# A change to a kernel

A Trainium2 kernel in Tile. Each change is traced through the code before it is run; then its result is given, and at the end why.

## The inputs

From the reference program:

~~~python
D_MODEL = 1024
BATCH = 1
SEQ = 512
DEPTH = 2
N_MIXERS = 3
ROPE_THETA = 500000.0
NORM_EPS = 1e-6
BLOCK = 128
NEG_INF = -1e30
SWA_HEADS = 16
SWA_KV_HEADS = 4
SWA_HEAD_DIM = D_MODEL // SWA_HEADS
SWA_GROUP = SWA_HEADS // SWA_KV_HEADS
SWA_WINDOW = 128
SWA_ROT = SWA_HEAD_DIM // 4
RWKV_HEAD_DIM = 64
RWKV_HEADS = D_MODEL // RWKV_HEAD_DIM
RWKV_DECAY_LORA = 64
RWKV_A_LORA = 64
RWKV_GATE_LORA = 160
RWKV_GN_EPS = 64e-5
MLA_HEADS = 16
MLA_NOPE = 64
MLA_ROPE = 32
MLA_V = 64
MLA_Q_LORA = 384
MLA_KV_LORA = 256
FFN_DIM = 2816
CONV_WIDTH = 3
F32 = jnp.float32
DEPTH_2 = 1
N_MEM = 256
A_HEADS = 4
A_HEAD_DIM = 64
A_V_DIM = 2 * A_HEAD_DIM
B_GROUPS = ((128, 1), (512, 4), (2048, 16))
B_HEADS_PER_GROUP = 4
B_HEAD_DIM = 128
C_HEADS = 4
C_HEAD_DIM = 128
N_BRANCHES = 3
BRANCH_WIDTH = 512
D_FF = -(-8 * D_MODEL // (3 * 256)) * 256
Q_BLOCK = 128
EPS = 1e-6
ALIBI_MAX_BIAS = 8.0
A_QK_COLS = A_HEADS * 2 * A_HEAD_DIM
A_V_COLS = A_HEADS * A_V_DIM
D_IN = sum(IN_SIZES)
def setup_inputs(seed=0):
    out = dict(first_inputs(seed))
    for name, value in second_inputs(seed + 1).items():
        if name != "x":
            out[name + "_2"] = value
    return out
def setup_inputs(seed=0):
    import zlib
    import numpy as np
    out = dict(_drawn_inputs(seed))
    spreads = {}
    factors = {'swa_q_gain': 6.419,
     'swa_k_gain': 5.587,
     'swa_sinks': 8.0,
     'rwkv_w1': 4.434,
     'rwkv_w2': 4.402,
     'rwkv_lnx_b': 7.229,
     'norm_mix_2': 4.928,
     'b_gate_2': 8.0,
     'a_q_norm_2': 8.0,
     'a_k_norm_2': 8.0,
     'a_lambda_q2_2': 44.368,
     'a_lambda_k2_2': 200.0,
     'a_subln_2': 29.43,
     'b_q_norm_2': 8.0,
     'b_k_norm_2': 8.0,
     'mem_norm_2': 8.0,
     'c_q_norm_2': 8.0,
     'c_k_norm_2': 8.0,
     'norm_ffn_2': 5.373}
    for name, (base, spread) in spreads.items():
        noise = np.random.default_rng([zlib.crc32(name.encode()), seed]).standard_normal(out[name].shape)
        drawn = base * np.exp(spread * noise) if base else spread * noise
        out[name] = __import__('jax').numpy.asarray(drawn.astype(out[name].dtype))
    for name, factor in factors.items():
        out[name] = (out[name] * factor).astype(out[name].dtype)
    return out
~~~

## The kernel

This version passes the check below. Parts that the changes do not touch are left out, as marked.

~~~python
from contextlib import ExitStack, contextmanager
import concourse.bass as bass
import concourse.tile as tile
import numpy as np
from concourse import mybir
F32 = mybir.dt.float32
F32R = mybir.dt.float32r
AF = mybir.ActivationFunctionType
ALU = mybir.AluOpType
AX = mybir.AxisListType
PSUM = bass.MemoryType.PSUM
P = 128
T = 512
D = 1024
KB = D // P
NT = T // P
FF = 2816
FB = FF // P
EPS = 1e-6
class Builder:
    def __init__(self, tc, ctx, ap, blocks=33):
        self.tc, self.nc, self.ap = tc, tc.nc, ap
        self.dp = ctx.enter_context(tc.tile_pool(name="drm", bufs=1, space=bass.MemoryType.DRAM))
        self.bp = ctx.enter_context(tc.tile_pool(name="blk", bufs=blocks))
        self.cp = ctx.enter_context(tc.tile_pool(name="cst", bufs=1))
        self.flip, self.dram, self.mem = 0, {}, None
    def blk(self, dt=F32, shape=None):
        return self.bp.tile(shape or [P, T], dt, name="b", tag="b")
    @contextmanager
    def phase(self, name, blocks, weights=True, **banks):
        self.nph = blocks
        with ExitStack() as st:
            def pool(tag, **kw):
                return st.enter_context(self.tc.tile_pool(name=name + tag, bufs=1, reuse_waits="tile", **kw))
            if weights:
                self.wp = pool("w")
            self.ph = pool("")
            if banks:
                st.enter_context(self.psum(name, **banks))
            yield
    @contextmanager
    def psum(self, name, **banks):
        self.banks = banks
        with self.tc.tile_pool(name=name + "p", bufs=1, reuse_waits="tile", space=PSUM) as self.pp:
            yield
    def pb(self, dt=F32):
        return self.ph.tile([P, T], dt, name="pb", tag="pb", bufs=self.nph)
    def lin(self):
        return self.bank("lin")
    def bank(self, tag):
        return self.pp.tile([P, T], F32, name=tag, tag=tag, bufs=self.banks[tag])
    def acc(self):
        return self.bank("acc")
    def att(self):
        return self.bank("att")
    def po(self):
        return self.bank("po")
    def sml(self, n, tag="s", bufs=None, dt=F32):
        return self.ph.tile([P, n], dt, name=tag, tag=f"{tag}{n}", bufs=bufs or 4)
    def const(self, name, dt=F32, pool=None):
        shape = list(self.ap[name].shape)
        t = (pool or self.cp).tile(shape, dt, name=name, tag=name)
        self.nc.sync.dma_start(out=t, in_=self.ap[name])
        return t
    def weights(self, src):
        nc = self.nc
        n = src.shape[-1]
        raw = self.wp.tile([P, 1024], F32, name="raw", tag="raw", bufs=4)
        nc.sync.dma_start(out=raw[:, :n], in_=src)
        wh = self.wp.tile([P, 1024], F32R, name="wh", tag="wh", bufs=2)
        wl = self.wp.tile([P, 1024], F32R, name="wl", tag="wl", bufs=2)
        nc.scalar.activation(wh[:, :n], raw[:, :n], AF.Copy)
        nc.vector.tensor_tensor(out=wl[:, :n], in0=raw[:, :n], in1=wh[:, :n].bitcast(F32), op=ALU.subtract)
        return wh, wl
    def split(self, src, h=None, l=None):
        nc = self.nc
        if h is None:
            h, l = self.blk(F32R), self.blk(F32R)
        nc.scalar.activation(h, src, AF.Copy)
        nc.vector.tensor_tensor(out=l, in0=src, in1=h.bitcast(F32), op=ALU.subtract)
        return h, l
    def mm3(self, ps, wh, wl, xh, xl, start, stop, shared=False):
        mm = self.nc.tensor.matmul
        mm(ps, lhsT=wh, rhs=xh, start=start, stop=False, skip_group_check=shared)
        mm(ps, lhsT=wh, rhs=xl, start=False, stop=False, skip_group_check=shared)
        mm(ps, lhsT=wl, rhs=xh, start=False, stop=stop, skip_group_check=shared)
    @staticmethod
    def end(steps):
        while True:
            try:
                next(steps)
            except StopIteration as stop:
                return stop.value
    def lin_block(self, src, hs, nt=T):
        return self.end(self.block_steps(src, hs, nt))
    def block_steps(self, src, hs, nt=T):
        kb = len(hs)
        ps = self.lin()
        for k0 in range(0, kb, 8):
            k1 = min(kb, k0 + 8)
            wh, wl = self.weights(src[:, k0 * P:k1 * P])
            for k in range(k0, k1):
                c = slice((k - k0) * P, (k - k0 + 1) * P)
                self.mm3(ps[:, :nt], wh[:, c], wl[:, c], hs[k][0], hs[k][1], k == 0, k == kb - 1)
                if k % 4 == 3:
                    yield
        return ps
    def lin_tok(self, src, hs, cols, nt=NT, t0=0):
        return self.end(self.tok_steps(src, hs, cols, nt, t0))
    def tok_steps(self, src, hs, cols, nt=NT, t0=0):
# ... lines 111 to 114 left out
        ps = [banks[t // per][:, t % per * cols:(t % per + 1) * cols] for t in range(nt)]
        for k0 in range(0, kb, step):
            k1 = min(kb, k0 + step)
            wh, wl = self.weights(src[:, k0 * cols:k1 * cols])
            for k in range(k0, k1):
                c = slice((k - k0) * cols, (k - k0 + 1) * cols)
                for t in range(nt):
                    s = slice((t0 + t) * P, (t0 + t + 1) * P)
                    self.mm3(ps[t], hs[k][0][:, s], hs[k][1][:, s], wh[:, c], wl[:, c], k == 0 and t % per == 0,
                             k == kb - 1, True)
                if k % 2:
                    yield
        return ps
    class Norm:
        def __init__(self, b, gain, parts=True):
            self.b, self.gain, self.hs, self.sum, self.parts = b, gain, [], None, parts
        def feed(self, x):
            b, nc = self.b, self.b.nc
            if self.parts:
# ... lines 134 to 137 left out
                nc.vector.scalar_tensor_tensor(out=l, in0=x, scalar=g, in1=h.bitcast(F32), op0=ALU.mult,
                                               op1=ALU.subtract)
                self.hs.append((h, l))
            sq = b.blk()
            nc.scalar.activation(sq, x, AF.Square)
# ... lines 143 to 148 left out
        def rows(self):
            b, nc = self.b, self.b.nc
            ps = b.acc()
            nc.tensor.matmul(ps, lhsT=b.ones, rhs=self.sum, start=True, stop=True)
            return b.rsqrt(ps, 1.0 / D, b.eps, b.blk())
        def cols(self):
            b, nc = self.b, self.b.nc
            ps = b.acc()
            for t in range(NT):
                nc.tensor.matmul(ps[:, t:t + 1], lhsT=self.sum[:, t * P:(t + 1) * P], rhs=b.ones[:, 0:1],
                                 start=True, stop=True)
            return b.rsqrt(ps[:, :NT], 1.0 / D, b.eps, b.sml(NT, "rc", 2))
    def rsqrt(self, src, scale, bias, out):
        self.nc.scalar.activation(out, src, AF.Ln, scale=scale, bias=bias)
        self.nc.scalar.activation(out, out, AF.Exp, scale=-0.5)
        return out
    def log_exp(self):
        self.tc.keep_in_program_order(self.nc.scalar.preload_act_table_set("natural_log_exp_and_others"))
    def evac(self, out, in_):
        self.flip ^= 1
        if self.flip:
            self.nc.scalar.activation(out, in_, AF.Copy)
        else:
            self.nc.vector.tensor_copy(out, in_)
    def setup(self):
        nc = self.nc
        self.ident = self.const("c_ident")
        self.ones = self.cp.tile([P, P], F32, name="ones", tag="ones")
        nc.vector.memset(self.ones, 1.0)
        self.epst = self.cp.tile([P, 1], F32, name="epst", tag="epst")
# ... lines 179 to 181 left out
        self.x = []
        for n in range(KB):
            t = self.blk()
            nc.sync.dma_start(out=t, in_=self.ap["xT"][:, n * T:(n + 1) * T])
            self.x.append(t)
    def v(self, name):
        o, n = VEC[name]
        return self.vec[:, o:o + n]
    def swa(self, norm):
        nc, ap = self.nc, self.ap
        self.log_exp()
        mask = self.const("c_swa_mask", pool=self.ph)
        rope = self.const("c_swa_rope", pool=self.ph)
        gain = self.const("r_swa", pool=self.ph)
        gq = self.ph.tile([P, 64], F32, name="gq", tag="gq")
# ... lines 197 to 199 left out
        nsink = self.ph.tile([P, 16], F32, name="nsink", tag="nsink")
        nc.vector.tensor_scalar(nsink, sinks, -1.0, None, op0=ALU.mult)
        kT = [self.ph.tile([P, 4, T], F32R, name=f"swa_k{i}", tag=f"swa_k{i}") for i in range(2)]
        vt = [self.ph.tile([P, 256], F32, name="v", tag="v", bufs=4) for _ in range(NT)]
        def begin(ps, t):
            raw = self.pb()
            nc.scalar.activation(raw[:, :256], ps, AF.Copy, scale=rc[:, t:t + 1])
            sq = self.pb()
            nc.scalar.activation(sq[:, :256], raw[:, :256], AF.Square)
            ss = self.sml(4, "ss", 6)
            nc.vector.tensor_reduce(ss, sq[:, :256].rearrange("p (h d) -> p h d", d=64), axis=AX.X, op=ALU.add)
            self.rsqrt(ss, 1.0 / 64, self.eps, ss)
            return raw, ss
        def heads(raw, ss, t, g):
# ... lines 214 to 225 left out
            return n3
        def keys(t, raw, ss):
            kn = heads(raw, ss, t, gk)[:, :, None, :].to_broadcast([P, 4, 2, 64])
            kd = [self.pb(F32R).rearrange("p (h two d) -> p h two d", two=2, d=64) for _ in range(2)]
            nc.scalar.activation(kd[0], kn, AF.Copy)
            nc.vector.tensor_tensor(out=kd[1], in0=kn, in1=kd[0].bitcast(F32), op=ALU.subtract)
            for i in range(2):
                ps = self.acc()
                for j in range(4):
                    nc.tensor.transpose(ps[:, j * P:(j + 1) * P], kd[i][:, j].rearrange("p two d -> p (two d)").bitcast(F32),
                                        self.ident)
                self.evac(kT[i][:, :, t * P:(t + 1) * P], ps.rearrange("p (h t) -> p h t", t=P))
        qT = {}
        def queries(g, t, raw, ss):
            qn = heads(raw, ss, t, gq)
            q = self.pb(F32R)
            q4 = q.rearrange("p (h two d) -> p h two d", two=2, d=64)
            nc.scalar.activation(q4[:, :, 0], qn, AF.Copy)
            nc.vector.tensor_tensor(out=q4[:, :, 1], in0=qn, in1=q4[:, :, 0].bitcast(F32), op=ALU.subtract)
            return g, t, q
        def stack(g, t, q):
            ps = self.acc()
            for j in range(4):
                nc.tensor.transpose(ps[:, j * P:(j + 1) * P], q[:, j * P:(j + 1) * P].bitcast(F32), self.ident)
            qT[g, t] = self.blk(F32R)
            self.evac(qT[g, t], ps)
        groups = [(i, kvh) for kvh in range(4) for i in range(NT)]
        def window(i):
            lo, hi = max(0, i - 1), min(NT, i + 2)
            return lo, hi - lo
        def scores(i, kvh):
            lo, nb = window(i)
            res = []
            for j in range(4):
                ps = self.att()
                for m in range(2):
                    nc.tensor.matmul(ps[:, :nb * P], lhsT=qT[kvh, i][:, j * P:(j + 1) * P],
                                     rhs=kT[m][:, kvh, lo * P:(lo + nb) * P], start=m == 0, stop=m == 1)
                res.append(ps)
            return res
        def softmax(i, kvh, ps):
# ... lines 267 to 271 left out
            for j in range(4):
                s = self.pb() if kvh < 2 else self.blk()
                nc.vector.tensor_tensor_reduce(out=s[:, :w], in0=ps[j][:, :w], in1=mk, scale=1.0, scalar=-3e38,
                                               op0=ALU.add, op1=ALU.max, accum_out=mx[:, j:j + 1])
                sc.append(s)
            neg = self.sml(4, "ng", 6)
            nc.vector.scalar_tensor_tensor(out=neg, in0=mx, scalar=-1.0, in1=nsink[:, 4 * kvh:4 * kvh + 4],
# ... lines 279 to 283 left out
            for j in range(4):
                nc.scalar.activation(sc[j][:, :w], sc[j][:, :w], AF.Exp, bias=neg[:, j:j + 1],
                                     accum_out=sm[:, j:j + 1])
            nc.vector.tensor_tensor(out=den, in0=den, in1=sm, op=ALU.add)
            nc.vector.reciprocal(den, den)
            return sc, den
        def turn(i, kvh, sc, den):
            lo, nb = window(i)
            pts = []
            for kb in range(nb):
                ps = self.acc()
                for j in range(4):
                    nc.tensor.transpose(ps[:, j * P:(j + 1) * P], sc[j][:, kb * P:(kb + 1) * P], self.ident)
                pt = self.pb()
                self.evac(pt, ps)
                pts.append(pt)
            return pts, den
        def values(i, kvh, pts, den):
# ... lines 302 to 313 left out
        def finish(i, kvh, ot):
            if i == 0:
                oT.extend((self.pb(F32R), self.pb(F32R)) for _ in range(2))
            ps = self.acc()
            for j in range(2):
                nc.tensor.transpose(ps[:, j * P:(j + 1) * P], ot[:, j * P:(j + 1) * P], self.ident)
            for j in range(2):
                h, l = oT[2 * kvh + j]
                c = slice(i * P, (i + 1) * P)
                nc.scalar.activation(h[:, c], ps[:, j * P:(j + 1) * P], AF.Copy)
                nc.vector.tensor_tensor(out=l[:, c], in0=ps[:, j * P:(j + 1) * P], in1=h[:, c].bitcast(F32),
                                        op=ALU.subtract)
        oT = []
        def project(part):
            nonlocal rc
            ps = yield from self.tok_steps(ap["swa_w"][part], norm.hs, 256)
            if part == 4:
                rc = norm.cols()
            if part == 5:
                for t in range(NT):
                    nc.scalar.activation(vt[t], ps[t], AF.Copy, scale=rc[:, t:t + 1])
            else:
                todo[part] = [(t, *begin(ps[t], t)) for t in range(NT)]
        def run(steps):
            for _ in steps:
                pass
        todo, rc = {}, None
        with self.psum("swa1", lin=2, att=3, acc=3):
            run(project(4))
            steps = project(5)
            for t in todo[4]:
                keys(*t)
                next(steps, None)
            run(steps)
            run(project(0))
            steps = project(1)
            for t in todo[0]:
                stack(*queries(0, *t))
                next(steps, None)
# ... lines 353 to 355 left out
            for n in range(len(groups) + stages[-1][0]):
# ... lines 357 to 364 left out
                if last:
                    stack(*last)
                last = queries(g + 1, *todo[g + 1][i]) if g < 3 else None
                for back, stage in stages:
                    m = n - back
# ... lines 370 to 374 left out
        return oT
    def project(self, src, hs, norm, perm=False):
        def order(t):
            return t.rearrange("p (i r) -> p r i", r=4) if perm else t
        for n in range(KB):
            ps = self.lin_block(src[n], hs)
            x = self.blk()
            self.nc.vector.tensor_tensor(out=x.rearrange("p (r i) -> p r i", r=4) if perm else x, in0=order(self.x[n]),
                                         in1=order(ps), op=ALU.add)
            self.x[n] = x
            if norm is not None:
                norm.feed(x)
    def rwkv_front(self, norm):
        nc, ap = self.nc, self.ap
        C = 64
        NC = T // C
        self.log_exp()
        rb = norm.rows()
        bones = self.const("c_rw_bones", pool=self.ph)
        rst = self.const("c_rw_rst", pool=self.ph)
        oka = self.ph.tile([P, KB], F32, name="oka", tag="oka")
        ka = self.v("k_a")
        nc.vector.tensor_scalar(oka, ka, -1.0, 1.0, op0=ALU.mult, op1=ALU.add)
        g = self.v("norm_tok1")
        mu = self.v("mu")
        hp, xx = [], []
        def mix(i, get=self.pb):
            hs = []
            for n in range(KB):
                if len(hp) == n:
                    h = self.ph.tile([P, T + 2], F32, name="h", tag="h", bufs=KB)
                    nc.gpsimd.memset(h[:, 0:1], 0.0)
                    nc.gpsimd.memset(h[:, T + 1:T + 2], 0.0)
                    nc.vector.scalar_tensor_tensor(out=h[:, 1:T + 1], in0=self.x[n], scalar=g[:, n:n + 1], in1=rb,
                                                   op0=ALU.mult, op1=ALU.mult)
                    s = self.ph.tile([P, T], F32, name="xx", tag="xx", bufs=KB)
                    nc.vector.tensor_tensor(out=s, in0=h[:, 0:T], in1=h[:, 2:T + 2], op=ALU.add)
                    nc.vector.scalar_tensor_tensor(out=s, in0=s, scalar=0.5, in1=h[:, 1:T + 1], op0=ALU.mult,
                                                   op1=ALU.subtract)
                    self.spill("x", n, self.x[n])
                    hp.append(h)
                    xx.append(s)
                m = self.blk()
                nc.vector.scalar_tensor_tensor(out=m, in0=xx[n], scalar=mu[:, i * KB + n:i * KB + n + 1],
                                               in1=hp[n][:, 1:T + 1], op0=ALU.mult, op1=ALU.add)
                hs.append(self.split(m, get(F32R), get(F32R)))
            return hs
        def block(name, p, hs, keep=True):
            t = self.blk()
            self.evac(t, self.lin_block(ap[f"rw_{name}"][p], hs))
            if keep:
                self.spill(name, p, t)
            return t
        def padded():
            return self.ph.tile([P, NC, C + 1], F32, name="cp", tag="cp", bufs=3)
        for _ in self.mem or self.memory():
            pass
        hs = mix(0)
        self.x = [None] * KB
        def first(i, name, j, func):
            ps = self.lin_block(ap[f"rw_{name}1"][j], low[i])
            if func is not None:
                t = self.blk()
                nc.scalar.activation(t, ps, func)
                ps = t
            return self.split(ps)
        low = {1: mix(1), 4: mix(4, self.blk)}
        for p in (0, 1, 2):
            block("r", p, hs)
        zw = first(1, "w", 0, AF.Tanh)
        low[5] = mix(5)
        for p in (3, 4):
            block("r", p, hs)
        sg = [first(5, "g", j, AF.Sigmoid) for j in range(2)]
        hk = mix(2)
        za = first(4, "a", 0, None)
        for p in (5, 6, 7):
            block("r", p, hs)
        hv = mix(3)
        def low_rank(p):
            col = slice(p, p + 1)
            a = []
            for d in range(2):
                wh, wl = self.weights(ap["rw_l2"][d][p])
                for i, (n, z) in enumerate((("w", zw), ("a", za))):
                    ps = self.lin()
                    self.mm3(ps, wh[:, i * P:(i + 1) * P], wl[:, i * P:(i + 1) * P], z[0], z[1], True, True)
                    bias = self.v(n + "0")[:, d * KB + p:d * KB + p + 1]
                    if i:
                        a.append(self.blk())
                        nc.scalar.activation(a[d], ps, AF.Sigmoid, bias=bias)
                    else:
                        t, cp = padded(), padded()
                        nc.vector.memset(t[:, :, 0:1], 0.0)
                        nc.scalar.activation(t[:, :, 1:], ps.rearrange("p (c t) -> p c t", t=C), AF.Sigmoid, bias=bias)
                        nc.vector.tensor_tensor_scan(out=cp.rearrange("p c t -> p (c t)"), data0=rst,
                                                     data1=t.rearrange("p c t -> p (c t)"), initial=0.0,
                                                     op0=ALU.mult, op1=ALU.add)
                        if d:
                            nc.vector.tensor_tensor(out=t, in0=cp[:, :, C:].to_broadcast([P, NC, C + 1]), in1=cp,
                                                    op=ALU.subtract)
                            cp = t
                        self.spill(f"c{d}", p, cp.rearrange("p c t -> p (c t)"))
            t = self.blk()
            self.evac(t, self.lin_block(ap["rw_g2"][p], sg))
            self.spill("g", p, t)
            k = block("k", p, hk, False)
            sq = self.blk()
            nc.scalar.activation(sq, k, AF.Square, scale=self.v("k_k")[:, col])
            ps = self.acc()
            nc.tensor.matmul(ps, lhsT=bones, rhs=sq, start=True, stop=True)
            nc.vector.tensor_scalar(sq, ps, 1e-24, None, op0=ALU.max)
            return k, sq, a
        def keys(p, k, sq, a):
            col = slice(p, p + 1)
            self.rsqrt(sq, 1.0, 0.0, sq)
            kk = self.blk()
            nc.vector.scalar_tensor_tensor(out=kk, in0=k, scalar=self.v("k_k")[:, col], in1=sq, op0=ALU.mult,
                                           op1=ALU.mult)
            self.spill("kk", p, kk)
            for d in range(2):
                b = self.blk()
                nc.vector.tensor_tensor(out=b, in0=kk, in1=a[d], op=ALU.mult)
                self.spill(f"b{d}", p, b)
                nc.scalar.activation(a[d], a[d], AF.Identity, scale=ka[:, col], bias=oka[:, col])
                nc.vector.tensor_tensor(out=a[d], in0=a[d], in1=k, op=ALU.mult)
                self.spill(f"k{d}", p, a[d])
            r = self.fetch("r", p)
            nc.vector.tensor_tensor(out=sq, in0=a[0], in1=a[1], op=ALU.add)
            nc.vector.scalar_tensor_tensor(out=r, in0=r, scalar=self.v("r_k")[:, col], in1=sq, op0=ALU.mult,
                                           op1=ALU.mult)
            ps = self.acc()
            nc.tensor.matmul(ps, lhsT=bones, rhs=r, start=True, stop=True)
            t = block("v", p, hv)
            nc.vector.tensor_tensor(out=r, in0=t, in1=ps, op=ALU.mult)
            self.spill("bonus", p, r)
        todo = []
        for p in range(0, KB, 2):
            done, todo = todo, [(n, *low_rank(n)) for n in (p, p + 1)]
            self.log_exp()
            for t in done:
                keys(*t)
        for t in todo:
            keys(*t)
    def spill(self, name, p, t):
        if name not in self.dram:
            self.dram[name] = self.dp.tile([KB, P, t.shape[-1]], F32, name=f"{name}d")
        self.nc.sync.dma_start(out=self.dram[name][p], in_=t)
    def fetch(self, name, p, t=None):
        t = self.blk() if t is None else t
        self.nc.sync.dma_start(out=t, in_=self.dram[name][p])
        return t
    def rwkv_scan(self):
        nc, ap = self.nc, self.ap
        C = 64
        NC = T // C
        CD = float(np.exp(-0.5))
        masks = self.const("c_rw_mask", pool=self.ph)
        bones = self.const("c_rw_bones", pool=self.ph)
        cent = self.const("c_rw_cent", pool=self.ph)
        gne = self.ph.tile([P, 1], F32, name="gne", tag="gne")
        nc.vector.memset(gne, 64e-5)
        self.log_exp()
        def c3(t):
            return t.rearrange("p (c t) -> p c t", t=C)
        def lane():
            return self.ph.tile([P, 32, 32], F32, name="lane", tag="lane", bufs=3)
        def prepare(p, q, at):
            kk, r = self.fetch("kk", p), self.fetch("r", p)
            res = []
            for d in range(2):
                e = self.ph.tile([P, NC, C + 1], F32, name="cp", tag="cp", bufs=3)
                self.fetch(f"c{d}", p, e.rearrange("p c t -> p (c t)"))
                b, k = (self.fetch(f"{n}{d}", p) for n in "bk")
                ei, ee = (e[:, :, 1:], e[:, :, :C]) if d == 0 else (e[:, :, :C], e[:, :, 1:])
                iv = self.pb()
                nc.scalar.activation(c3(iv), ei, AF.Exp, scale=CD)
                nc.scalar.activation(e, e, AF.Exp, scale=-CD)
                dc = self.ph.tile([P, NC], F32, name="dc", tag="dc", bufs=8)
                nc.vector.tensor_copy(dc, e[:, :, C if d == 0 else 0])
                ar = [self.pb(), self.pb()]
                bk = [self.pb(), self.pb()]
                ro, ao = (0, C) if d == 0 else (C, 0)
                def put(tiles, off, i0, i1, scalar=None):
                    for h in range(2):
                        o = tiles[h].rearrange("p (c x) -> p c x", x=2 * C)[:, :, off:off + C]
                        s = slice(h * 4, h * 4 + 4)
                        if scalar is None:
                            nc.vector.tensor_tensor(out=o, in0=i0[:, s], in1=i1[:, s], op=ALU.mult)
                        else:
                            nc.vector.scalar_tensor_tensor(out=o, in0=i0[:, s], scalar=scalar, in1=i1[:, s],
                                                           op0=ALU.mult, op1=ALU.mult)
# ... lines 567 to 570 left out
                for h in range(2):
                    ps = [self.acc() for j in range(2)]
                    for c in range(4):
                        s = slice(c * P, (c + 1) * P)
                        for j in range(2):
                            nc.tensor.matmul(ps[j][:, s], lhsT=bk[h][64 * j:64 * j + 64, s],
                                             rhs=ar[h][64 * j:64 * j + 64, s], start=True, stop=True)
                    for j in range(2):
                        nc.vector.tensor_tensor(
# ... lines 580 to 583 left out
                for h in range(2):
# ... lines 585 to 589 left out
                    nc.scalar.activation(t, ps, AF.Copy)
                    bt.append(t)
                res.append([ar, bt, None, dc])
            return res
        def values(res, v):
            uvs = [[], []]
            for h in range(2):
# ... lines 597 to 603 left out
                for d in range(2):
# ... lines 605 to 607 left out
                    nc.scalar.activation(t[vo:vo + C, :], ps[vo:vo + C, :], AF.Copy)
                    uvs[d].append(t)
            for d in range(2):
                res[d][2] = uvs[d]
        def invert(at):
            quads = [(1, 0), (1, 32), (0, 64), (0, 96)]
            lo, hi = slice(0, 64), slice(64, 128)
            X = lane()
# ... lines 616 to 618 left out
            L = lane()
            nc.vector.transpose(out=L[hi], in_=X[hi].rearrange("p m t -> p t m"))
            nc.vector.transpose(out=L[lo].rearrange("p i j -> p j i"), in_=X[lo].rearrange("p m t -> p t m"))
            X = lane()
            nc.vector.tensor_copy(X, L)
            nc.vector.memset(X.rearrange("p i j -> p (i j)")[:, 0:1024:33], 1.0)
            for j in range(1, 31):
                n = 31 - j
                tmp = self.ph.tile([P, 256], F32, name="tmp", tag="tmp", bufs=2)[:, :n * j].rearrange("p (n j) -> p n j", j=j)
# ... lines 628 to 635 left out
            E = lane()
# ... lines 637 to 640 left out
            for h in range(2):
                ps = self.bank("chn")
                for m in range(16):
                    for d in range(2):
                        a, b = spec[d]
                        nc.tensor.matmul(ps[b:b + 32, m * 32:(m + 1) * 32], lhsT=at[d][h][a:a + 32, m, b:b + 32],
                                         rhs=et[a:a + 32, h * 16 + m, :], start=True, stop=True)
                for d in range(2):
                    b = spec[d][1]
                    nc.scalar.activation(q[b:b + 32, h * 16:h * 16 + 16, :],
                                         ps[b:b + 32].rearrange("p (m x) -> p m x", x=32), AF.Copy)
            for h in range(2):
                ps = self.bank("chn")
                for m in range(16):
                    for d in range(2):
                        a, b = spec[d]
                        nc.tensor.matmul(ps[a:a + 32, m * 32:(m + 1) * 32], lhsT=q[b:b + 32, h * 16 + m, :],
                                         rhs=E[b:b + 32, h * 16 + m, :], start=True, stop=True)
                for d in range(2):
                    a, b = spec[d]
# ... lines 661 to 664 left out
        def chain(g, prep, at):
            st, ys = {}, []
            for q in range(2):
                values(prep[q], self.fetch("v", 2 * g + q))
                ys.append(self.bank("yt"))
                for d in range(2):
                    s = self.ph.tile([P, P], F32, name="st", tag="st", bufs=8)
# ... lines 672 to 674 left out
            rows = [(slice(0, C), slice(C, P)), (slice(C, P), slice(0, C))]
            def mm(out, lhsT, rhs, start=False):
                nc.tensor.matmul(out, lhsT=lhsT, rhs=rhs, start=start, stop=True, skip_group_check=True)
            def copy(q, out, in_, scale=None):
                if q == 0:
                    nc.scalar.activation(out, in_, AF.Copy, scale=1.0 if scale is None else scale)
                elif scale is None:
                    nc.vector.tensor_copy(out, in_)
                else:
                    nc.vector.tensor_scalar(out, in_, scale, None, op0=ALU.mult)
            def before(step, q):
                b = self.bank("chn")
                ops = []
                for d in range(2):
                    ar, bt, uv, dc = prep[q][d]
                    c = step if d == 0 else NC - 1 - step
                    h, c4 = c // 4, c % 4
                    ops.append((ar[h][:, c4 * P:c4 * P + P], bt[h][:, c4 * P:c4 * P + P],
                                uv[h][:, c4 * P:c4 * P + P], dc[:, c:c + 1], st[q, d],
                                [at[d][h][:, (q * 2 + j) * 4 + c4] for j in range(2)],
# ... lines 695 to 700 left out
            for step in range(NC):
                last = step == NC - 1
                nxt = []
                for q in range(2):
# ... lines 705 to 711 left out
                    w = self.ph.tile([P, P], F32, name="w", tag="w", bufs=4)
# ... lines 713 to 721 left out
                    if not last:
# ... lines 723 to 725 left out
                        for ar, bt, uv, dc, s, m, y, n, rr, aa in ops:
                            copy(q, s, n, dc)
                        nxt.append(before(step + 1, q))
                    for d, (ar, bt, uv, dc, s, m, y, n, rr, aa) in enumerate(ops):
                        for j in range(2):
# ... lines 731 to 733 left out
        def finish(p, y):
            col = slice(p, p + 1)
            g, v = self.fetch("g", p), self.fetch("bonus", p)
            yt, sq = self.blk(), self.blk()
            nc.scalar.activation(yt, y, AF.Copy)
            ps = self.acc()
            nc.tensor.matmul(ps, lhsT=cent, rhs=yt, start=True, stop=True)
            nc.scalar.activation(yt, ps, AF.Copy)
            nc.scalar.activation(sq, yt, AF.Square)
            ps = self.acc()
            nc.tensor.matmul(ps, lhsT=bones, rhs=sq, start=True, stop=True)
            self.rsqrt(ps, 1.0 / 64, gne, sq)
            nc.vector.tensor_tensor(out=yt, in0=yt, in1=sq, op=ALU.mult)
            nc.scalar.activation(yt, yt, AF.Identity, scale=self.v("lnx_w")[:, col], bias=self.v("lnx_b")[:, col])
            nc.vector.tensor_tensor(out=yt, in0=yt, in1=v, op=ALU.add)
            nc.vector.tensor_tensor(out=yt, in0=yt, in1=g, op=ALU.mult)
            self.spill("z", p, yt)
        ats, prep = {}, {}
        def ready(g, q):
            if q == 0:
                ats[g] = [[self.ph.tile([P, 16, P], F32, name="at", tag="at", bufs=8) for h in range(2)]
                          for d in range(2)]
            prep[g, q] = prepare(2 * g + q, q, ats[g])
# ... lines 757 to 767 left out
    def rwkv_out(self, norm):
        zs = [self.split(self.fetch("z", n), self.pb(F32R), self.pb(F32R)) for n in range(KB)]
        self.x = [self.fetch("x", n) for n in range(KB)]
        self.project(self.ap["rw_o"], zs, norm)
    def conv_ffn(self, i, norm):
        nc, ap = self.nc, self.ap
        self.log_exp()
        rb = norm.rows()
        gs = []
        cw = self.v(f"conv{i}")
        def conv(ps, n):
            u = self.ph.tile([P, T + 2], F32, name="u", tag="u", bufs=3)
            nc.gpsimd.memset(u[:, 0:1], 0.0)
            nc.gpsimd.memset(u[:, T + 1:T + 2], 0.0)
            nc.vector.tensor_tensor(out=u[:, 1:T + 1], in0=ps, in1=rb, op=ALU.mult)
            a = self.blk()
            o = 4 * n
            nc.scalar.activation(a, u[:, 0:T], AF.Identity, scale=cw[:, o:o + 1], bias=cw[:, o + 3:o + 4])
            for s in (1, 2):
                nc.vector.scalar_tensor_tensor(out=a, in0=u[:, s:s + T], scalar=cw[:, o + s:o + s + 1], in1=a,
                                               op0=ALU.mult, op1=ALU.add)
            return a
        for n in range(FB):
            ga = conv(self.lin_block(ap[f"ffn_up{i}"][n], norm.hs), n)
            va = conv(self.lin_block(ap[f"ffn_up{i}"][FB + n], norm.hs), FB + n)
            nc.scalar.activation(ga, ga, AF.Silu)
            nc.vector.tensor_tensor(out=va, in0=va, in1=ga, op=ALU.mult)
            gs.append(self.split(va, self.pb(F32R), self.pb(F32R)))
        return gs
    def head_norm(self, ps, rows, ones, dim, gain, out, n=T):
        self.norm_end(*self.norm_begin(ps, rows, n), ones, dim, gain, out, n)
        return out
    def norm_begin(self, ps, rows, n=T):
        nc = self.nc
        raw = self.blk()
        nc.vector.tensor_tensor(out=raw[:, :n], in0=ps, in1=rows[:, :n], op=ALU.mult)
        sq = self.blk()
        nc.scalar.activation(sq[:, :n], raw[:, :n], AF.Square)
        return raw, sq
    def norm_end(self, raw, sq, ones, dim, gain, out, n=T):
        nc = self.nc
        p2 = self.acc()
        nc.tensor.matmul(p2[:, :n], lhsT=ones, rhs=sq[:, :n], start=True, stop=True)
        self.rsqrt(p2[:, :n], 1.0 / dim, self.eps, sq[:, :n])
        halves = [(out, slice(0, P))] if not isinstance(out, list) else list(zip(out, (slice(0, 64), slice(64, P))))
        for t, c in halves:
            nc.vector.scalar_tensor_tensor(out=t[c], in0=raw[c, :n], scalar=gain[c], in1=sq[c, :n], op0=ALU.mult,
                                           op1=ALU.mult)
    def memory(self):
        nc, ap = self.nc, self.ap
        N = 256
        g = self.v("mem_norm")
        hs, total = [], None
        for n in range(0, KB, 2):
            raw = self.blk()
            nc.sync.dma_start(out=raw, in_=ap["memT"][:, n * N:(n + 2) * N])
# ... lines 824 to 830 left out
            for j in range(2):
                c = slice(j * N, (j + 1) * N)
                nc.scalar.activation(h[:, c], raw[:, c], AF.Copy, scale=g[:, n + j:n + j + 1])
                nc.vector.scalar_tensor_tensor(out=l[:, c], in0=raw[:, c], scalar=g[:, n + j:n + j + 1],
                                               in1=h[:, c].bitcast(F32), op0=ALU.mult, op1=ALU.subtract)
                hs.append((h[:, c], l[:, c]))
        ps = self.acc()
        for j in range(2):
# ... lines 839 to 841 left out
        ps = self.acc()
# ... lines 843 to 846 left out
        cols = self.rsqrt(ps[:, :2], 1.0 / D, self.eps, self.cp.tile([P, 2], F32, name="mcols", tag="mcols"))
        yield
        for h in range(4):
            ps = self.lin_block(ap["mem_k"][h], hs, N)
            if h % 2 == 0:
                k = self.blk()
# ... lines 853 to 888 left out
    def turn(self, parts):
        res = []
        for b0 in range(0, len(parts), 4):
            ps = self.acc()
            some = parts[b0:b0 + 4]
            for j, p in enumerate(some):
                self.nc.tensor.transpose(ps[:, j * P:(j + 1) * P], p, self.ident)
            t = self.pb()
            self.evac(t[:, :len(some) * P], ps[:, :len(some) * P])
            res += [t[:, j * P:(j + 1) * P] for j in range(len(some))]
        return res
    def weigh(self, pts, vs):
        ps = self.acc()[:, :P]
        for b, (p, v) in enumerate(zip(pts, vs)):
            self.nc.tensor.matmul(ps, lhsT=p, rhs=v, start=b == 0, stop=b == len(vs) - 1)
        return ps
    def pipeline(self, units, stages, beside, per):
        got = {}
        for n in range(len(units) + stages[-1][0]):
            for back, stage in stages:
                m = n - back
                if 0 <= m < len(units):
                    got[m] = stage(*units[m], *(got.pop(m, None) or ()))
            for _ in range(per):
                next(beside, None)
    def mixers(self, norm):
# ... lines 915 to 917 left out
        hs = norm.hs
        bones = self.const("c_rw_bones", pool=self.ph)
        row = self.const("r_b2", pool=self.ph)
        gq = self.ph.tile([P, 3], F32, name="gq2", tag="gq2")
# ... lines 922 to 924 left out
        lam = self.ph.tile([P, 4], F32, name="lam", tag="lam")
        junk = self.ph.tile([P, 64], F32, name="junk", tag="junk")
# ... lines 927 to 934 left out
        sub = self.ph.tile([P, 1], F32, name="sub", tag="sub")
# ... lines 936 to 938 left out
        def some():
            return [self.pb() for _ in range(4)]
        def project(outs, name, n0, ones, dim, gain):
            last = None
            for n, out in enumerate(outs):
                ps = yield from self.block_steps(ap[name][n0 + n], hs)
                raw, sq = self.norm_begin(ps, rows)
                if last:
                    self.norm_end(*last)
                last = raw, sq, ones, dim, gain, out
            yield
            self.norm_end(*last)
        def emit(g, o, r, gain=None):
            ps = self.acc()
            for h in range(4):
                nc.tensor.transpose(ps[:, h * P:(h + 1) * P], o[:, h * P:(h + 1) * P], self.ident)
            for h in range(4):
                nc.scalar.activation(outs[g][h][:, r * P:(r + 1) * P], ps[:, h * P:(h + 1) * P], AF.Copy,
                                     scale=1.0 if gain is None else gain)
        def b4(t):
            return t[:, :, None].to_broadcast([P, 4, P])
        def h4(t):
            return t.rearrange("p (h d) -> p h d", d=P)
        def token_major(o, r, h, pts, den, vs):
            nc.scalar.activation(o[r][:, h * P:(h + 1) * P], self.weigh(pts, vs), AF.Copy, scale=den)
# ... lines 964 to 970 left out
        def first():
            yield from project(aq, "w_aq", 0, bones, 64, gq[:, 0:1])
            yield from project(ak, "w_ak", 0, bones, 64, self.v("a_k"))
            for c in range(2):
                v = yield from self.tok_steps(ap["w_av"][c], hs, 256)
                for t in range(NT):
                    nc.scalar.activation(av[t][:, c * 256:(c + 1) * 256], v[t], AF.Copy, scale=cols[:, t:t + 1])
        def scores_c(r, h):
            ps = self.att()
            nc.tensor.matmul(ps[:, :256], lhsT=cq[h][:, r * P:(r + 1) * P],
                             rhs=ck[h // 2][:, h % 2 * 256:h % 2 * 256 + 256], start=True, stop=True)
            p = self.pb()
            den = self.softmax([(ps[:, :256], None, p[:, :256])])
            nc.vector.reciprocal(den, den)
            return p, den
        def turn_c(r, h, p, den):
            return self.turn([p[:, 0:P], p[:, P:2 * P]]), den
        def values_c(r, h, pts, den):
            if h == 0:
                o[r] = self.pb()
            token_major(o, r, h, pts, den, [cv[t][:, h * P:h * P + P] for t in range(2)])
            return ()
        def emit_c(r, h):
            if h == 3:
                emit(2, o.pop(r), r)
# ... lines 996 to 999 left out
        def windows(h, w):
            q, k, vs = w[h] = [[self.pb() for _ in range(n)] for n in (3, 3, 4)]
            yield from project(q, "w_bq", 3 * h, self.ones, 128, gq[:, 1:2])
            yield from project(k, "w_bk", 3 * h, self.ones, 128, self.v("b_k"))
            for t2 in range(2):
                v = yield from self.tok_steps(ap["w_bv"][h], hs, 384, 2, 2 * t2)
                for t in range(2):
                    nc.scalar.activation(vs[2 * t2 + t][:, :384], v[t], AF.Copy, scale=cols[:, 2 * t2 + t:2 * t2 + t + 1])
        def scores_a(r, h):
            bias = self.pb()
            nc.sync.dma_start(out=bias, in_=ap["c_a_bias"][r, h])
            pr, sums = [], []
            for c in range(2):
                ps = self.att()
                nc.tensor.matmul(ps, lhsT=aq[h][c][:, r * P:(r + 1) * P], rhs=ak[h], start=True, stop=True)
                p = self.pb()
                sums.append(self.softmax([(ps, bias, p)]))
                pr.append(p)
            return pr, sums
        def turn_a(r, h, pr, sums):
            den, f = self.sml(1, "dn", 6), self.sml(1, "f", 4)
            nc.vector.reciprocal(den, sums[0])
            nc.vector.reciprocal(f, sums[1])
            nc.vector.tensor_tensor(out=f, in0=f, in1=sums[0], op=ALU.mult)
            nc.vector.tensor_tensor(out=f, in0=f, in1=nlam, op=ALU.mult)
            nc.vector.scalar_tensor_tensor(out=pr[0], in0=pr[1], scalar=f, in1=pr[0], op0=ALU.mult, op1=ALU.add)
            return self.turn([pr[0][:, j * P:(j + 1) * P] for j in range(4)]), den
        def values_a(r, h, pts, den):
            if h == 0:
                o[r] = self.pb()
            token_major(o, r, h, pts, den, [av[t][:, h * P:(h + 1) * P] for t in range(NT)])
            if h == 3:
                sq = self.pb()
                nc.scalar.activation(sq, o[r], AF.Square)
                ss = self.sml(4, "sb", 3)
                nc.vector.tensor_reduce(ss, h4(sq), axis=AX.X, op=ALU.add)
                self.rsqrt(ss, 1.0 / P, self.eps, ss)
                nc.vector.tensor_tensor(out=h4(o[r]), in0=h4(o[r]), in1=b4(ss), op=ALU.mult)
            return ()
        def emit_a(r, h):
            if h == 3:
                emit(0, o.pop(r), r, sub[:, 0:1])
# ... lines 1042 to 1061 left out
        def turn_b(h, r, e0, e1, den):
            return self.turn([e0[:, j * P:(j + 1) * P] for j in range(4)] + [e1[:, 0:P], e1[:, P:2 * P]]), den
        def values_b(h, r, pts, den):
            vs = w[h][2]
            o = self.ph.tile([P, P], F32, name="bo", tag="bo", bufs=3)
            ps = self.weigh(pts, [vs[t][:, 0:P] for t in range(NT)] + [vs[r][:, P:2 * P], vs[r][:, 2 * P:3 * P]])
            nc.scalar.activation(o, ps, AF.Copy, scale=den)
            return (o,)
        def emit_b(h, r, o):
            ps = self.acc()
            nc.tensor.transpose(ps[:, :P], o, self.ident)
            self.evac(outs[1][h][:, r * P:(r + 1) * P], ps[:, :P])
# ... lines 1074 to 1122 left out
VEC = {}
def _pack_fm(w):
    k, n = w.shape
    return np.ascontiguousarray(w.reshape(k // P, P, n // P, P).transpose(2, 1, 0, 3).reshape(n // P, P, k))
def _pack_tok(w, cols):
    k, n = w.shape
    return np.ascontiguousarray(w.reshape(k // P, P, n // cols, cols).transpose(2, 1, 0, 3).reshape(n // cols, P, -1))
def _fm(v):
    return v.reshape(-1, P).T
def _pack(inp):
# ... lines 1133 to 1137 left out
    def add(name, arr):
        VEC[name] = (sum(x.shape[1] for x in vec), arr.shape[1])
        vec.append(arr)
# ... lines 1141 to 1172 left out
    o["c_rw_rst"] = np.tile((np.arange(T // 64 * 65) % 65 != 0).astype(np.float32)[None], (P, 1))
    for n in ("mem_norm", "norm_mix", "norm_ffn", "b_gate"):
        add(n, _fm(a[n + "_2"][0]))
    for n in ("a_q", "a_k"):
        add(n, _fm(np.tile(a[n + "_norm_2"][0], 2)))
# ... lines 1178 to 1186 left out
    def by_head(w):
        return w.reshape(D, 3, 4, P).transpose(0, 2, 1, 3).reshape(D, -1)
# ... lines 1189 to 1191 left out
    o["r_b2"] = np.tile(np.concatenate([a[f"a_lambda_{n}_2"][0] for n in ("q1", "k1", "q2", "k2")])[None], (P, 1))
# ... lines 1193 to 1206 left out
    bias = np.empty((4, 4, P, 768), np.float32)
# ... lines 1208 to 1217 left out
    o["r_swa"] = np.tile(r[None], (P, 1))
# ... lines 1219 to 1229 left out
    def gain(i):
        names = {"f": "norm_ch0", "g": "norm_ch1", "b": "norm_mix", "h": "norm_ffn", "a": "norm_tok0", "r": "norm_tok1"}
        if i >= len(stages):
            return None
        return b.Norm(b, b.v(names[stages[i]]), parts=stages[i] != "r")
# ... lines 1235 to 1272 left out
def kernel(**inputs):
# ... lines 1274 to 1277 left out
    ap = {k: nc.dram_tensor(f"in_{k}", v.shape, F32, kind="ExternalInput").ap() for k, v in arrays.items()}
    out = nc.dram_tensor("out_x", (P, KB * T), F32, kind="ExternalOutput").ap()
# ... lines 1280 to 1286 left out
~~~

## The check

Each version is built for the chip and then run in the instruction-level simulator with its race detector on. The run must end, and the outputs must be finite and agree with the reference within bounds. A version can fail by a data race, a semaphore race, a deadlock, NaN or inf, wrong values, a read of memory that it has not written, or a refusal by the build. The simulator fills memory that was never written with NaN and refuses most reads of bytes that still belong to an earlier tile. Tile gives a tile its slot at its first write; tiles of one tag take their slots in the order in which the code first writes them, while other ready work may be reordered; a deadlock over slots is found when the kernel is built.

## Change 1, to the kernel above

~~~diff
--- before.py
+++ after.py
@@ -419,8 +419,8 @@
                                                in1=hp[n][:, 1:T + 1], op0=ALU.mult, op1=ALU.add)
                 hs.append(self.split(m, get(F32R), get(F32R)))
             return hs
-        def block(name, p, hs, keep=True):
-            t = self.blk()
+        def block(name, p, hs, keep=True, get=self.blk):
+            t = get()
             self.evac(t, self.lin_block(ap[f"rw_{name}"][p], hs))
             if keep:
                 self.spill(name, p, t)
@@ -453,7 +453,6 @@
         hv = mix(3)
         def low_rank(p):
             col = slice(p, p + 1)
-            a = []
             for d in range(2):
                 wh, wl = self.weights(ap["rw_l2"][d][p])
                 for i, (n, z) in enumerate((("w", zw), ("a", za))):
@@ -461,8 +460,9 @@
                     self.mm3(ps, wh[:, i * P:(i + 1) * P], wl[:, i * P:(i + 1) * P], z[0], z[1], True, True)
                     bias = self.v(n + "0")[:, d * KB + p:d * KB + p + 1]
                     if i:
-                        a.append(self.blk())
-                        nc.scalar.activation(a[d], ps, AF.Sigmoid, bias=bias)
+                        t = self.blk()
+                        nc.scalar.activation(t, ps, AF.Sigmoid, bias=bias)
+                        self.spill(f"a{d}", p, t)
                     else:
                         t, cp = padded(), padded()
                         nc.vector.memset(t[:, :, 0:1], 0.0)
@@ -475,18 +475,19 @@
                                                     op=ALU.subtract)
                             cp = t
                         self.spill(f"c{d}", p, cp.rearrange("p c t -> p (c t)"))
-            t = self.blk()
-            self.evac(t, self.lin_block(ap["rw_g2"][p], sg))
-            self.spill("g", p, t)
-            k = block("k", p, hk, False)
-            sq = self.blk()
+            k = block("k", p, hk, False, self.pb)
+            sq = self.pb()
             nc.scalar.activation(sq, k, AF.Square, scale=self.v("k_k")[:, col])
             ps = self.acc()
             nc.tensor.matmul(ps, lhsT=bones, rhs=sq, start=True, stop=True)
             nc.vector.tensor_scalar(sq, ps, 1e-24, None, op0=ALU.max)
-            return k, sq, a
-        def keys(p, k, sq, a):
+            return k, sq
+        def keys(p, k, sq):
             col = slice(p, p + 1)
+            a = [self.fetch(f"a{d}", p) for d in range(2)]
+            t = self.blk()
+            self.evac(t, self.lin_block(ap["rw_g2"][p], sg))
+            self.spill("g", p, t)
             self.rsqrt(sq, 1.0, 0.0, sq)
             kk = self.blk()
             nc.vector.scalar_tensor_tensor(out=kk, in0=k, scalar=self.v("k_k")[:, col], in1=sq, op0=ALU.mult,
@@ -508,14 +509,10 @@
             t = block("v", p, hv)
             nc.vector.tensor_tensor(out=r, in0=t, in1=ps, op=ALU.mult)
             self.spill("bonus", p, r)
-        todo = []
-        for p in range(0, KB, 2):
-            done, todo = todo, [(n, *low_rank(n)) for n in (p, p + 1)]
-            self.log_exp()
-            for t in done:
-                keys(*t)
-        for t in todo:
-            keys(*t)
+        todo = [low_rank(p) for p in range(KB)]
+        self.log_exp()
+        for p in range(KB):
+            keys(p, *todo[p])
     def spill(self, name, p, t):
         if name not in self.dram:
             self.dram[name] = self.dp.tile([KB, P, t.shape[-1]], F32, name=f"{name}d")
~~~

### Trace

1. The hunks in order.
   - `block` gains `get=self.blk`, so its result tile can come from tag "b" or from tag "pb".
   - `low_rank` drops the list `a`. The sigmoid result goes to a fresh "b" tile and is spilled to DRAM under "a0" or "a1".
   - The `rw_g2` product moves from `low_rank` to `keys`. `k` and `sq` move from tag "b" to tag "pb". The return value is `k, sq`.
   - `keys` takes `(p, k, sq)` and fetches `a0` and `a1` into "b" tiles.
   - The driver runs all eight `low_rank` calls, then `log_exp`, then all eight `keys` calls, instead of working in pairs.

2. The new DRAM names. `spill(f"a{d}", p, t)` creates `[KB, P, T]` at its first call and writes row p. `fetch(f"a{d}", p)` reads row p into a `[P, T]` tile. Rows 0 to 7 of both names are written by the eight `low_rank` calls before any `keys` call in program order. Printed spill names are x, r, c0, c1, g, kk, b0, b1, k0, k1, v, bonus and z, so neither a0 nor a1 collides. A DMA that reads what another wrote has to wait on the first one's completion semaphore, as the Trainium skill says in its DMA page. That wait comes from the tracked DRAM tile, the same way as for `fetch("r", p)`. Closed.

3. The name `t` in `low_rank`. In the `i == 1` branch it is the sigmoid tile. In the `i == 0` branch it is `padded()`. Each is spilled or consumed before being rebound. In `keys`, `t` is first the g tile, spilled at once, and later the v tile from `block("v", p, hv)`. Is a stale value read anywhere? `in0=t` for the bonus follows the rebinding to v, so no.

4. Operand legality. `self.pb()` is `[P, T]` F32 in SBUF, like `self.blk()`. The ones-block matmul takes `rhs=sq` in F32 as before. The `tensor_scalar` reads one PSUM tensor and writes SBUF. `a[d]` is fetched whole, then scaled in place and spilled as `k{d}`. The multiply into `b` precedes that overwrite. Nothing illegal.

5. Activation tables. All sigmoids now precede the single `log_exp`. `keys` adds `self.evac`, a Copy, beside Ln and Exp. Copy is in every set, so no wrong table follows.

6. Tag "b" pressure. Formerly up to four results of `k, sq, a0, a1` were live in "b", 16 tiles. Now the a tiles die at their spill. In `keys`, about two a tiles, g, kk, b, r and v are live beside `zw`, `za` and `sg` (8 tiles). That is less than before. Closed.

7. Tag "pb": who holds slots when `low_rank(0)` starts? Each `mix(i)` with the default `get` takes 8 pairs, 16 slots. The order of first writes is mix(0), mix(1), mix(5), mix(2), mix(3).
   - mix(0) is read by `block("r", p, hs)` for p = 0 to 7.
   - mix(1) ends with `zw`.
   - mix(5) ends with `sg`.
   - mix(2) is `hk`, read by `block("k", p, hk, ...)` for p = 0 to 7.
   - mix(3) is `hv`, read by `block("v", p, hv)` for p = 0 to 7 in `keys`.
   At the start of `low_rank`, `hk` and `hv` are live, 32 slots. The earlier peak is also 32, since `low[4]` is placed in "b" by `mix(4, self.blk)`. The old code took no other printed "pb" tile in this function.

8. New demand. `k` and `sq` for p = 0 to 7 are 16 tiles, all live until `keys`, which now follow every `low_rank`. Together with `hk` and `hv` this asks for up to 48 slots. The phase's `blocks` value sits in left-out lines, and the diff does not change it. Can it be 48?

9. Space bound for 48. Per partition:
   - 48 slots x 2048 = 98304.
   - "h": 8 x 2080 (2056 padded to a multiple of 32) = 16640.
   - "xx": 8 x 2048 = 16384.
   - "cp": 3 x 8 x 65 x 4 = 6240.
   - Weights: raw 4 x 4096 = 16384, wh 8192, wl 8192, together 32768.
   The sum is 170336. Usable SBUF is about 208 KiB = 212992 bytes by the Trainium skill's SBUF page. That leaves about 42500, or 20 blocks of 2048, before any constant. The default is `blocks=33`, 67584 bytes, giving 237920 in all. Even a smaller override must hold `self.x` (8) beside this phase's `mix(4, self.blk)` or another live set. With 33 blocks, 32 slots give 98304 - 32768 = 65536 for "pb" and 205152 in total, leaving about 7700 bytes for `ident`, `ones`, `vec`, `bones`, `rst` (2080) and the small tiles. With `ident` and `ones` at 512 each, `bones` likely 512 and `rst` 2080, about 4100 bytes remain for `vec` and the rest. So at the default block count the phase has 32 slots, or at best one or two more.

10. Run with 32 slots. `low_rank(0)`: the matmuls of block k for p = 0 read `hk` and fill a "lin" bank. `self.evac(t, ...)` is the first write of k0 and needs a "pb" slot. All 32 belong to `hk` and `hv`. A slot of `hk` frees only after its last reader, the k matmuls of p = 7. Those need a "lin" bank. PSUM has 8 banks, "acc" takes some, and lin tiles are handed out in order with the k0 bank unevacuated. The k matmuls of p = 1, 2, and so on each pin another bank, so p = 7 is not reached. A slot of `hv` frees only after `block("v", 7, hv)` in `keys`, and `keys` needs k and sq first. The cycle is closed: k0's slot waits on readers that wait on k0.

11. Would one or two extra slots escape? k0 and sq0 would take two. k1 then waits, and the k matmuls of p = 7 still need banks behind the k1 to k6 products, one each, beside the rotating w and a products. The 8 banks less those of "acc" do not cover that. The cycle remains.

12. Why the old code passed: k and sq came from "b" and at most four sets were live, released by `keys` two at a time. The diff moves these lifetimes onto a tag whose holders `hk` and `hv` outlive all eight calls.

13. Weighing. The DRAM round trip, names, tables and operands hold. The one fault is the slot cycle on "pb", independent of timing and found when the kernel is built. The remaining doubt is the unseen slot count of the phase and a possible non-default block count. The space sum makes a sufficient count implausible. The forecast is a deadlock over slots at build.

Verdict before the run: it deadlocks (chance of passing: 14 in 100).

### Result

The version deadlocked.

~~~text
DeadlockException: Deadlock detected!
Tile pb_6697 (needed by I-6729, InstActivation from kernel.py::170) is waiting for a slot of tag 'pb' (without tag= or offset=, a tile's tag is its name) of pool 'rw1' (bufs=32); all of that tag's slots are held by pb_6415, pb_6416, pb_6421, pb_6422, pb_6427, pb_6428, pb_6433, pb_6434, pb_6439, pb_6440, pb_6445, pb_6446, pb_6451, pb_6452, pb_6457, pb_6458, pb_6600, pb_6601, pb_6606, pb_6607, pb_6612, pb_6613, pb_6618, pb_6619, pb_6624, pb_6625, pb_6630, pb_6631, pb_6636, pb_6637, pb_6642, pb_6643.
Tile lin_6996 (needed by I-6997, InstMatmult from kernel.py::84) is waiting for a slot of tag 'lin' (without tag= or offset=, a tile's tag is its name) of pool 'rw1p' (bufs=4); all of that tag's slots are held by lin_6698, lin_6783, lin_6868, lin_6953.
Tile wh_7041 (needed by I-7043, InstActivation from kernel.py::72) is waiting for a slot of tag 'wh' (without tag= or offset=, a tile's tag is its name) of pool 'rw1w' (bufs=2); all of that tag's slots are held by wh_6992, wh_7015.
Tile raw_7160 (needed by I-7161, InstDMACopy from kernel.py::69) is waiting for a slot of tag 'raw' (without tag= or offset=, a tile's tag is its name) of pool 'rw1w' (bufs=4); all of that tag's slots are held by raw_7039, raw_7075, raw_7098, raw_7124.
If the tiles on a line above must be live at the same time, raise bufs= for their tag or give some of them another tag.
  line 1277, in kernel: with tile.TileContext(nc, schedule_with_timeline_sim=True) as tc:
~~~

## Trying a fix

Step 10 found this: pb_6697 is k0 without a slot among the 32 of 'pb', and lin_6698 to lin_6953 fill the four 'lin' banks behind it. A repair needs 16 slots outside "pb"; tags "xx" and "h" offer eight each, idle after mix(3).

~~~diff
--- before.py
+++ after.py
@@ -476,6 +476,6 @@
                             cp = t
                         self.spill(f"c{d}", p, cp.rearrange("p c t -> p (c t)"))
-            k = block("k", p, hk, False, self.pb)
-            sq = self.pb()
+            k = block("k", p, hk, False, lambda: self.ph.tile([P, T], F32, name="xx", tag="xx", bufs=KB))
+            sq = self.ph.tile([P, T + 2], F32, name="h", tag="h", bufs=KB)[:, :T]
             nc.scalar.activation(sq, k, AF.Square, scale=self.v("k_k")[:, col])
             ps = self.acc()
~~~

The eight k tiles take the eight "xx" slots and the eight sq tiles the eight "h" slots. Their old holders are last read in mix(3), before low_rank(0), so no slot waits on hk or hv. No space is added, and each sq slice is fully written before it is read. The new risk is a second slot cycle in "b", whose printed load is lower than before the change, or a fault in the DRAM round trip of a0 and a1; neither seems likely. Chance of passing: 88 in 100.

The patched version passed the check.

The run confirms that k and sq fit outside "pb" and that the "b" load and the a0 and a1 round trip pass with them; the patched version was not run on a chip. The patch cures the cycle without new tiles or space. It places 16 tiles outside "pb", but a repair does not need that many there: the k products of p = 7 are the last readers of `hk`, so k and sq of p = 7 could take its slots. It gives up the change's placement of k and sq in "pb" and ties both to the slot counts of "xx" and "h", whose KB slots each they fill exactly.

## Why change 1 failed

The rule that decides the case is that a tile waits for a slot of its tag at its first write, and that a slot frees only after its holder's last reader. The first half comes from the check's text and the message. Where no other slot of the waiting tile's tag can come free, a holder whose last reader waits for the waiting tile, directly or through a slot of another tag that the waiting tile holds up, can never free its slot. Here the "lin" banks are that link.

The passing kernel held `hk` and `hv` in "pb" too, but took `k` and `sq` from "b" and consumed them one pair of p behind.

On a chip. The build stops while the instructions are being ordered, so no program exists and nothing reaches a chip.

The trace in hindsight. The forecast was right, by the real cause. Steps 7, 8 and 10 decided it. Step 6 counts `zw` and `za` as live in `keys`, but their last readers are the products of `low_rank(7)`, which come before every `keys` call in the code; only `sg` is still read there. Step 10 is right that the `hv` slots are not freed, but the product of `block("v", 7, hv)` reads neither k nor sq; it is held back by the "lin" banks, which are handed out in code order. Step 12 says that `hk` and `hv` outlive all eight calls; that holds for `hv`, while `hk` is last read by the k products inside the eighth call. Step 9 has one unsupported claim: a smaller override "must hold `self.x` (8) beside this phase's `mix(4, self.blk)` or another live set". `self.x = [None] * KB` stands after `hs = mix(0)` and before `low` is built, so nothing requires the eight x tiles beside `mix(4, self.blk)`, and the other set is not named. Its sums recount correctly: 170336, 237920 and 205152 bytes. Step 9 rested on the default `blocks=33` because the construction of `Builder` is in left-out lines, as is the phase's call that sets the "pb" and "lin" counts. The message settles those two, "pb" bufs=32 and "lin" bufs=4, so step 11's case of extra slots did not arise; it does not give the count of "b". The patched version supports step 13: the DRAM round trip, the names and the tables passed once the slot cycle was gone.

To carry over. When a change moves per-iteration results to another tag and defers their consumers past the whole loop, add all iterations' tiles to the operands already live in that tag and compare the sum with the tag's slot count. Where the sum is larger, check whether enough slots can be released without waiting, directly or through another tag, for a tile that has no slot yet.
